# A change to a kernel

A Trainium2 kernel in Tile for eight cores. Each change is traced through the code before it is run; then its result is given, and at the end why.

## The inputs

From the reference program:

~~~python
D_MODEL = 2048
BATCH = 1
SEQ = 256
DEPTH = 1
CHUNK = 64
CONV_WIDTH = 1024
CONV_K = 3
HG_HEADS = 8
HG_DK = 128
HG_DV = 128
HG_WIDTH = HG_HEADS * HG_DK
HG_CHUNK = 16
ATT_HEADS = 8
ATT_DH = 128
ATT_WIDTH = ATT_HEADS * ATT_DH
ATT_LEFT_CHUNKS = 8
BAND = ATT_LEFT_CHUNKS + 1
MAX_REL_DIST = 256
D_FF = 4 * D_MODEL
PLE_DIM = 256
N_BRANCH = 3
EPS = 1e-6
LB_FLOOR = 1e-30
MASK_VALUE = -1e30
IN_COLS = 3 * CONV_WIDTH + 4 * HG_WIDTH + 3 * ATT_WIDTH + N_BRANCH * D_MODEL
kernel_name = "hybrid_gated_conv_hgrn2_chunkattn_encoder"
_drawn_inputs = setup_float32
def setup_float32(seed: int = 0) -> dict:
    key = jax.random.key(0)
    ks = jax.random.split(key, 20)
    f32 = jnp.float32
    def nrm(k, shape, scale):
        return jax.random.normal(k, shape, f32) * scale
    return {
        "x": nrm(ks[0], (BATCH, SEQ, D_MODEL), 1.0),
        "p": nrm(ks[1], (DEPTH, BATCH, SEQ, PLE_DIM), 1.0),
        "w_in": nrm(ks[2], (DEPTH, D_MODEL, IN_COLS), D_MODEL ** -0.5),
        "conv_w": nrm(ks[3], (DEPTH, CONV_K, CONV_WIDTH), CONV_K ** -0.5),
        "hg_lb_logits": nrm(ks[4], (DEPTH, HG_WIDTH), 0.5),
        "hg_norm_g": 1.0 + nrm(ks[5], (DEPTH, HG_DV), 0.02),
        "att_rel_bias": nrm(ks[6], (DEPTH, ATT_HEADS, 2 * MAX_REL_DIST + 1), 0.2),
        "w_branch": nrm(ks[7], (DEPTH, N_BRANCH, CONV_WIDTH, D_MODEL), CONV_WIDTH ** -0.5),
        "w_o": nrm(ks[8], (DEPTH, D_MODEL, D_MODEL), D_MODEL ** -0.5),
        "w_ff1": nrm(ks[9], (DEPTH, D_MODEL, D_FF), D_MODEL ** -0.5),
        "w_ff2": nrm(ks[10], (DEPTH, D_FF, D_MODEL), D_FF ** -0.5),
        "w_ple_in": nrm(ks[11], (DEPTH, PLE_DIM, D_MODEL), PLE_DIM ** -0.5),
        "w_ple_gate": nrm(ks[12], (DEPTH, D_MODEL, D_MODEL), D_MODEL ** -0.5),
        "g_mix": 1.0 + nrm(ks[13], (DEPTH, D_MODEL), 0.02),
        "g_ff": 1.0 + nrm(ks[14], (DEPTH, D_MODEL), 0.02),
        "g_ple": 1.0 + nrm(ks[15], (DEPTH, D_MODEL), 0.02),
        "g_final": 1.0 + nrm(ks[16], (D_MODEL,), 0.02),
    }
def setup_float32(seed=0):
    import zlib
    import numpy as np
    out = dict(_drawn_inputs(seed))
    spreads = {}
    factors = {'hg_norm_g': 8.0, 'att_rel_bias': 4.234, 'g_ff': 3.489, 'g_ple': 8.0, 'g_final': 2.904}
    for name, (base, spread) in spreads.items():
        noise = np.random.default_rng([zlib.crc32(name.encode()), seed]).standard_normal(out[name].shape)
        drawn = base * np.exp(spread * noise) if base else spread * noise
        out[name] = __import__('jax').numpy.asarray(drawn.astype(out[name].dtype))
    for name, factor in factors.items():
        out[name] = (out[name] * factor).astype(out[name].dtype)
    return out
def setup_inputs():
    return {k: jnp.asarray(v).astype(jnp.bfloat16) for k, v in setup_float32(0).items()}
~~~

## The kernel

This version passes the check below. Lines that stand in the diff are not repeated here, as marked.

~~~python
import ml_dtypes
import numpy as np
from concourse import bass, mybir
F32 = mybir.dt.float32
BF = mybir.dt.bfloat16
AF = mybir.ActivationFunctionType
OP = mybir.AluOpType
AX = mybir.AxisListType.X
GROUPS = [list(range(8))]
EPS = 1e-6
LOG_FLOOR = float(np.log(np.float32(1e-30)))
LN_SET = "natural_log_exp_and_others"
TANH_SET = "exp_and_others"
DEPTH_DMA = 3
def input_shard_spec():
    c = ("core_a", "core_b", "hbm")
    return {
# ... lines 18 to 24 stand in the diff
        "att_rel_bias": (None, c, None),
        "g_ff": (None, c),
        "g_ple": (None, c),
        "g_final": (c,),
    }
def _consts():
    s = np.arange(128)[:, None]
    t = np.arange(128)[None, :]
    blocks = [(s == t), np.ones((128, 128), bool)]
    for l in range(7):
        b = 1 << l
        blocks.append((s // (2 * b) == t // (2 * b)) & ((s // b) % 2 == 0) & ((t // b) % 2 == 1))
    blocks.append(s == t)
    blocks.append(s + t == 127)
    return np.concatenate([x.astype(ml_dtypes.bfloat16) for x in blocks], axis=1)
def kernel(tc, ins, outs):
    nc = tc.nc
    out = outs[0]
    PE, V, S, P = nc.tensor, nc.vector, nc.scalar, nc.gpsimd
    w_in = ins["w_in"]
    SPE, ACT, PEE, POOL = mybir.EngineType.SP, mybir.EngineType.Activation, mybir.EngineType.PE, mybir.EngineType.Pool
    with (
        tc.sbuf_pool(name="keep", bufs=1) as kp,
        tc.sbuf_pool(name="wts", bufs=16) as wp,
        tc.sbuf_pool(name="tmp", bufs=2) as tp,
        tc.psum_pool(name="pmm", bufs=5) as pm,
        tc.psum_pool(name="paux", bufs=3) as pa,
    ):
        def keep(shape, dt, name, tag=None):
            return kp.tile(shape, dt, name=name, tag=tag or name)
        def mm_tile(shape, dt=F32):
            return pm.tile(shape, dt, name="mm", tag="mm")
        def aux_tile(shape, dt=F32):
            return pa.tile(shape, dt, name="aux", tag="aux")
        stream = []
        def sync_dep(a, b):
            tc.add_manual_dep(
                a.ins, b.ins.name, mybir.DependencyInfo(mybir.DependencyClass.Sync, mybir.DependencyReason.DATA),
                reason="order",
            )
        def wload(dst, src, after=None):
            d = nc.sync.dma_start(out=dst, in_=src)
            if after is not None:
                sync_dep(d, after)
            if len(stream) >= DEPTH_DMA:
                sync_dep(d, stream[-DEPTH_DMA])
            stream.append(d)
# ... lines 72 to 91 stand in the diff
        vecs = keep([24, 128], BF, "vecs")
        eps = keep([128, 1], F32, "eps")
        V.memset(eps[:], EPS)
        nfl = keep([128, 1], F32, "nfl")
        V.memset(nfl[:], -LOG_FLOOR)
        one1 = keep([128, 1], F32, "one1")
        V.memset(one1[:], 1.0)
        ones_f = keep([128, 256], F32, "ones_f")
        V.memset(ones_f[:], 1.0)
        u = keep([128, 258], F32, "u")
        V.memset(u[:, 0:2], 0.0)
        cst = keep([128, 10 * 128], BF, "cst")
        ones = cst[:, 0:128]
        anti = cst[:, 9 * 128:10 * 128]
        mask = cst[:, 128:9 * 128].rearrange("p (l t) -> p l t", l=8)
        BT = keep([128, 256], BF, "BT")
        gfin = keep([128, 256], BF, "gfin")
        wpi = keep([128, 2, 256], BF, "wpi")
        pt_in = keep([128, 2, 256], BF, "pt_in")
        xo = keep([128, 2, 256], BF, "xo")
# ... lines 112 to 118 stand in the diff
                sem = sems.pop()
                inc = cc.remote_dma_broadcast_einops(dst, src, remote_sem=sem, **kw)
                cc.wait_inc(sem, inc, acquire=[acq])
            def gather(dst, src):
                bcast(dst, src, dst, repeat="R p f -> S p R f")
            def gather1(dst, src):
                bcast(dst.rearrange("p (r f) -> p r f", f=1), src, dst, repeat="R p f -> S p R f")
            S.preload_act_table_set(LN_SET)
            wload(xt[:, 0, :], ins["x"][0, 0:128, :])
            nc.sync.dma_start(out=ident[:], in_=cst_d[:, 0:128])
            nc.sync.dma_start(out=vecs[0:16, :], in_=ins["g_mix"][0, :].rearrange("(k p) -> k p", p=128))
            wload(xt[:, 1, :], ins["x"][0, 128:256, :])
            pid = nc.sync.partition_id()
            def load_head(n, g):
                v = wtile(128)
                wload(v, w_in[0, :, bass.ds(pid * 128 + g * 1024, 128)].rearrange("(k p) c -> p k c", p=128))
                W[n] = v
            def load_gate(b):
                base = 10240 + 2048 * b
                W["gate", b] = []
                for hk in range(2):
                    v = wtile(256)
# ... lines 141 to 174 stand in the diff
            for t in range(2):
                ss = tp.tile([128, 2], F32, name="ss")
                S.activation(jj[:, 0:NA], xt[:, t, 0:NA], AF.Square, accum_out=ss[:, 0:1])
                V.scalar_tensor_tensor(out=jj[:, NA:], in0=xt[:, t, NA:], scalar=1.0, in1=xt[:, t, NA:], op0=OP.mult, op1=OP.mult, accum_out=ss[:, 1:2])
                st = tp.tile([128, 1], F32, name="st")
                V.tensor_tensor(st[:], ss[:, 0:1], ss[:, 1:2], OP.add)
                S.activation(st[:], st[:], AF.Ln, bias=eps[:], scale=1.0 / 2048)
                r = tp.tile([128, 1], F32, name="r")
                S.activation(r[:], st[:], AF.Exp, scale=-0.5)
                dg = keep([128, 128], BF, f"dgx{t}")
                V.tensor_scalar(out=dg[:], in0=ident[:], scalar1=r[:], scalar2=None, op0=OP.mult)
                dgs.append(dg)
            for t in range(2):
                for q in range(4):
                    pt = (mm_tile if q % 2 else aux_tile)([128, 4, 128])
                    for k in range(4):
                        c = q * 4 + k
                        PE.matmul(pt[:, k, :], xt[:, t, c * 128:(c + 1) * 128], dgs[t][:], start=True, stop=True)
                    if q in (0, 2) or (t, q) == (1, 1):
                        V.tensor_tensor(xT[:, q * 4:(q + 1) * 4, t * 128:(t + 1) * 128], pt[:], gmf[:, q * 4:(q + 1) * 4].unsqueeze(2).to_broadcast([128, 4, 128]), OP.mult)
                    else:
                        for k in range(4):
                            c = q * 4 + k
                            S.activation(xT[:, c, t * 128:(t + 1) * 128], pt[:, k, :], AF.Copy, scale=gmf[:, c:c + 1])
            def proj_T(w):
                ps = mm_tile([128, 256])
# ... lines 201 to 214 stand in the diff
                for k in range(16):
                    PE.matmul(ps[:], W["gate", b][k // 8][:, k % 8, cb * 128:(cb + 1) * 128], xT[:, k, :], start=k == 0, stop=k == 15)
                return ps
            ps_z = proj_T(W["hf"])
            az = keep([128, 256], F32, "az")
            ls = keep([128, 256], F32, "ls")
            lk = keep([128, 256], F32, "lk")
            S.activation(az[:], ps_z[:], AF.Abs)
            S.activation(az[:], az[:], AF.Exp, scale=-1.0)
            S.activation(az[:], az[:], AF.Ln, bias=one1[:])
            V.scalar_tensor_tensor(out=ls[:], in0=ps_z[:], scalar=0.0, in1=az[:], op0=OP.min, op1=OP.subtract)
            V.tensor_tensor(lk[:], ls[:], ps_z[:], OP.subtract)
            kb = keep([128, 256], BF, "kb")
            S.activation(az[:], ls[:], AF.Abs, bias=nfl[:])
            S.activation(az[:], az[:], AF.Exp, scale=-1.0)
            S.activation(az[:], az[:], AF.Ln, bias=one1[:])
            S.activation(kb[:], lk[:], AF.Exp)
# ... lines 232 to 240 stand in the diff
            V.tensor_copy(vT[:], pv2[:])
            gff, gple, cw = vT[:, 16:18], vT[:, 18:20], vT[:, 20:23]
            ngh = keep([128, 1], F32, "ngh")
            V.tensor_scalar(out=ngh[:], in0=vT[:, 23:24], scalar1=0.5, scalar2=None, op0=OP.mult)
            D = keep([128, 8, 256], F32, "D", "rD")
            for l in range(8):
                b = 1 << l
                n = 256 // (2 * b)
# ... lines 249 to 272 stand in the diff
                Am = AM[:, t]
                for q4 in range(2):
                    psA = aux_tile([128, 4, 128])
                    for j in range(4):
                        l = q4 * 4 + j
                        if l < 7:
                            xx = X[:, l, t * 128:(t + 1) * 128]
                            PE.matmul(psA[:, j, :], xx, xx, start=True, stop=True)
                        else:
                            PE.matmul(psA[:, j, :], kb[:, t * 128:(t + 1) * 128], qb[:, t * 128:(t + 1) * 128], start=True, stop=True)
                    V.tensor_tensor(Am[:, q4 * 4:(q4 + 1) * 4, :], psA[:], mask[:, q4 * 4:(q4 + 1) * 4, :], OP.mult)
                V.tensor_tensor(Am[:, 0:4, :], Am[:, 0:4, :], Am[:, 4:8, :], OP.add)
                V.tensor_tensor(Am[:, 0:2, :], Am[:, 0:2, :], Am[:, 2:4, :], OP.add)
                A1 = keep([128, 128], BF, f"A{t}")
                V.tensor_tensor(A1[:], Am[:, 0, :], Am[:, 1, :], OP.add)
                As.append(A1)
            psx = aux_tile([128, 128])
# ... lines 290 to 298 stand in the diff
            PE.matmul(pso[:, 0:128], v[:, 0, :], As[0][:], start=True, stop=True)
            PE.matmul(pso[:, 128:256], v[:, 1, :], As[1][:], start=True, stop=False)
            PE.matmul(pso[:, 128:256], v[:, 0, :], Ax[:], start=False, stop=True)
            oc = keep([128, 256], F32, "oc")
            S.copy(oc[:], pso[:])
            osq = keep([128, 256], BF, "osq")
            V.tensor_tensor(osq[:], oc[:], oc[:], OP.mult)
            ps = gate_mm(1, 1)
            S.copy(gt[:, 1, 1, :], ps[:])
            psn = aux_tile([128, 256])
            PE.matmul(psn[:], ones, osq[:], start=True, stop=True)
            rs = keep([128, 256], F32, "rs")
            S.activation(rs[:], psn[:], AF.Ln, bias=eps[:], scale=1.0 / 128)
            S.activation(rs[:], rs[:], AF.Exp, scale=-0.5)
# ... lines 313 to 397 stand in the diff
                h1 = keep([128, 2, 128], F32, f"h1T{t}")
                hp = keep([128, 256], BF, f"hp{t}")
                sq = keep([128, 2, 128], BF, f"sq{t}")
# ... lines 401 to 433 stand in the diff
                for cb in range(2):
                    V.tensor_scalar(out=hg_[:, cb, :], in0=h1T[t][:, cb, :], scalar1=gple[:, cb:cb + 1], scalar2=None, op0=OP.mult)
                h1g.append(hg_)
            def sumsq(sq, dst, name):
                pss = aux_tile([128, 1])
                for cb in range(2):
                    PE.matmul(pss[:], sq[:, cb, :], ones[:, 0:1], start=cb == 0, stop=cb == 1)
                ssl = keep([128, 1], F32, name)
# ... lines 442 to 510 stand in the diff
                psh = aux_tile([128, 256])
                for cb in range(2):
                    PE.matmul(psh[:, cb * 128:(cb + 1) * 128], h2b[t][:, cb, :], ident[:], start=True, stop=True)
                h2n[t] = keep([128, 256], F32, f"h2n{t}", ("thg", "hgc")[t])
                h2g[t] = keep([128, 256], F32, f"h2g{t}", ("lk", "Gc")[t])
                V.tensor_tensor(h2g[t][:], psh[:], gfin[:], OP.mult)
                V.tensor_copy(h2n[t][:], psh[:])
            pls = []
            def ple_in():
                ptp = aux_tile([128, 2, 2, 128], BF)
                for kk in range(2):
                    for t in range(2):
                        PE.transpose(ptp[:, kk, t, :], pt_in[:, t, kk * 128:(kk + 1) * 128], ident[:])
                pT = keep([128, 2, 256], BF, "pT")
                V.tensor_copy(pT[:], ptp[:].rearrange("p k t c -> p k (t c)"))
                for t in range(2):
                    psp = aux_tile([128, 256])
                    for kk in range(2):
                        PE.matmul(psp[:], pT[:, kk, t * 128:(t + 1) * 128], wpi[:, kk, :], start=kk == 0, stop=kk == 1)
                    pl = keep([128, 256], F32, f"pls{t}", ("ccs", "cv")[t])
                    V.tensor_scalar(out=pl[:], in0=psp[:], scalar1=0.5, scalar2=None, op0=OP.mult)
                    pls.append(pl)
                    plg[t] = keep([128, 256], F32, f"plg{t}", ("az", "ls")[t])
                    V.tensor_tensor(plg[t][:], pl[:], gfin[:], OP.mult)
            def rnorm(src, name):
                s_ = keep([128, 1], F32, name)
                V.tensor_reduce(out=s_[:], in_=src, axis=AX, op=OP.add)
                S.activation(s_[:], s_[:], AF.Ln, bias=eps[:], scale=1.0 / 2048)
                S.activation(s_[:], s_[:], AF.Exp, scale=-0.5)
                return s_
            def ple_mm(t, cbs):
                if t not in psgs:
                    psgs[t] = mm_tile([128, 256])
                for cb in cbs:
                    for r in range(8):
                        k = r * 2 + cb
                        PE.matmul(psgs[t][:], h2ga[t][:, r, cb * 128:(cb + 1) * 128], W["pg"][k // 8][:, k % 8, :], start=cb == 0 and r == 0, stop=cb == 1 and r == 7)
            def ple_post(t):
                s2 = rnorm(ss2a[t][:], f"s2{t}")
                hr = tp.tile([128, 1], F32, name="hr")
                V.tensor_scalar(out=hr[:], in0=s2[:], scalar1=0.5, scalar2=None, op0=OP.mult)
                S.preload_act_table_set(TANH_SET)
                th = tp.tile([128, 256], F32, name="th")
                S.activation(th[:], psgs[t][:], AF.Tanh, scale=hr[:])
                S.preload_act_table_set(LN_SET)
                ta = tp.tile([128, 256], F32, name="ta")
                V.scalar_tensor_tensor(out=ta[:], in0=th[:], scalar=1.0, in1=plg[t][:], op0=OP.add, op1=OP.mult)
                h3p = keep([128, 256], BF, f"h3p{t}")
                V.tensor_tensor(h3p[:], ta[:], h2g[t][:], OP.add)
                gather(h3a[t][:], h3p[:])
                h3 = tp.tile([128, 256], F32, name="h3")
                V.scalar_tensor_tensor(out=h3[:], in0=th[:], scalar=1.0, in1=pls[t][:], op0=OP.add, op1=OP.mult)
                V.tensor_tensor(h3[:], h3[:], h2n[t][:], OP.add)
                ssl3 = keep([128, 1], F32, f"ssl3{t}")
                S.activation(th[:], h3[:], AF.Square, accum_out=ssl3[:])
                gather1(ss3a[t][:], ssl3[:])
            def final(t):
                s3 = rnorm(ss3a[t][:], f"s3{t}")
                h3f = h3a[t][:].rearrange("p r f -> p (r f)")
                c = 1408
                V.tensor_scalar(out=ots[:, t, 0:c], in0=h3f[:, 0:c], scalar1=s3[:], scalar2=None, op0=OP.mult)
# ... lines 572 to 587 stand in the diff
            ple_post(1)
            final(0)
            final(1)
~~~

## The check

Each version is built for the chip and then run in the instruction-level simulator with its race detector on. The run must end, and the outputs must be finite and agree with the reference within bounds. A version can fail by a data race, a semaphore race, a deadlock, NaN or inf, wrong values, a read of memory that it has not written, or a refusal by the build. The simulator fills memory that was never written with NaN and refuses most reads of bytes that still belong to an earlier tile. Tile gives a tile its slot at its first write; tiles of one tag take their slots in the order in which the code first writes them, while other ready work may be reordered; a deadlock over slots is found when the kernel is built. The race detector takes semaphore waits and drains, with what follows from them, as order. Queue order serves between TensorE's matmuls and transposes, except in the row-tile case below; on another engine it does not order a compute instruction's write after an earlier compute instruction's read, whatever the distance. It also counts as data races, when nothing orders them, two engines on one PSUM bank and 32-partition quadrant, reads included; two matmuls from different row tiles of one tiling mode into one bank and quadrant; and two Pool instructions in which different Q7 cores both read or both write the same 16 partitions, the cores being counted from each operand's start partition. A wait on an engine's compute instruction covers its earlier compute instructions. Most reads of SBUF or PSUM bytes last written under another tensor's name are refused, padding included.

## Change 1, to the kernel above

~~~diff
--- before.py
+++ after.py
@@ -18,7 +18,7 @@
         "w_branch": (None, None, None, c),
         "w_o": (None, None, c),
         "w_ff1": (None, None, c),
-        "w_ff2": (None, c, None),
+        "w_ff2": (None, None, c),
         "w_ple_in": (None, None, c),
         "w_ple_gate": (None, None, c),
         "conv_w": (None, None, c),
@@ -72,20 +72,21 @@
         def wtile(c):
             w = wp.tile([128, 2048], BF, name="w", tag="w")
             return w[:].rearrange("p (k c) -> p k c", c=c)
-        def load_cols(src, after=None):
-            v = wtile(256)
+        def load_cols(src, after=None, c=256):
+            v = wtile(c)
             wload(v, src.rearrange("(k p) c -> p k c", p=128), after)
             return v
         yga = [keep([128, 8, 256], BF, f"yga{i}") for i in range(3)]
-        mga = [keep([128, 8, 256], BF, f"mga{t}") for t in range(2)]
+        mgp = keep([128, 2, 8, 256], BF, "mga", "rM")
+        mga = [mgp[:, t] for t in range(2)]
         hga = [keep([128, 8, 256], BF, f"hga{t}") for t in range(2)]
         ssa = [keep([128, 8], F32, f"ssa{t}") for t in range(2)]
-        rcv = [keep([128, 8, 256], BF, f"rcv{t}") for t in range(2)]
+        rcv = keep([128, 8, 256], BF, "rcv")
         h2ga = [keep([128, 8, 256], BF, f"h2ga{t}") for t in range(2)]
         ss2a = [keep([128, 8], F32, f"ss2a{t}") for t in range(2)]
         h3a = [keep([128, 8, 256], BF, f"h3a{t}") for t in range(2)]
         ss3a = [keep([128, 8], F32, f"ss3a{t}") for t in range(2)]
-        shared = yga + mga + hga + ssa + rcv + h2ga + ss2a + h3a + ss3a
+        shared1 = [mgp[:], rcv[:]] + [x[:] for x in yga + hga + ssa]
         cst_d = nc.inline_tensor(_consts(), name="consts")
         xt = keep([128, 2, 2048], BF, "xt", "rA")
         ident = keep([128, 128], BF, "ident")
@@ -112,7 +113,7 @@
         W = {}
         with (
             tc.manual_schedule(engines={SPE, ACT, PEE, POOL}),
-            tc.collective(replica_groups=GROUPS, shared_outs=[s[:] for s in shared], sems=21) as cc,
+            tc.collective(replica_groups=GROUPS, shared_outs=shared1, sems=14) as cc,
         ):
             sems = list(cc.sems)
             def bcast(dst, src, acq, **kw):
@@ -141,34 +142,39 @@
                     wload(v, w_in[0, hk * 1024:(hk + 1) * 1024, bass.ds(pid * 256 + base, 256)].rearrange("(k p) c -> p k c", p=128))
                     W["gate", b].append(v)
             load_head("hf", 4)
-            load_head("hq", 3)
+            gcol = (pid + 1 + (pid + 5) // 8) * 1024
+            for p in range(2):
+                for j in range(4):
+                    W["grp", p, j] = load_cols(w_in[0, j * 512:(j + 1) * 512, bass.ds(gcol + p * 512, 512)], c=512)
             for lo, src in ((16, ins["g_ff"][0, :]), (18, ins["g_ple"][0, :])):
                 nc.sync.dma_start(out=vecs[lo:lo + 2, :], in_=src.rearrange("(k p) -> k p", p=128))
             nc.sync.dma_start(out=vecs[20:23, :], in_=ins["conv_w"][0, :, :])
             nc.sync.dma_start(out=vecs[23:24, :], in_=ins["hg_norm_g"][0, :].rearrange("(o p) -> o p", o=1))
             load_gate(2)
-            load_head("hi", 5)
-            load_head("hg", 6)
             wload(cst[:], cst_d[:, 128:1408])
-            load_head("aq", 7)
-            load_head("ak", 8)
-            load_gate(1)
             rb_ap = ins["att_rel_bias"][0, 0, :]
             nc.sync.dma_start(out=BT[:], in_=bass.AP(tensor=rb_ap.tensor, offset=rb_ap.offset + 129, ap=[[1, 128], [1, 256]]))
-            load_head("av", 9)
+            load_head("cb", 0)
+            load_gate(1)
             load_gate(0)
-            load_head("cc", 1)
-            load_head("ch", 2)
-            load_head("cb", 0)
             for b in (2, 1, 0):
                 W["br", b] = load_cols(ins["w_branch"][0, b, :, :])
             W["o"] = [load_cols(ins["w_o"][0, i * 1024:(i + 1) * 1024, :]) for i in range(2)]
             nc.sync.dma_start(out=xo[:], in_=ins["x"][0, :, bass.ds(pid * 256, 256)].rearrange("(t p) c -> p t c", p=128))
+            for q in range(4):
+                for kh in range(2):
+                    W["f1", q, kh] = load_cols(ins["w_ff1"][0, kh * 1024:(kh + 1) * 1024, q * 256:(q + 1) * 256])
+            for r in range(8):
+                W["f2", r] = load_cols(ins["w_ff2"][0, r * 1024:(r + 1) * 1024, :])
+            nc.sync.dma_start(out=wpi[:], in_=ins["w_ple_in"][0, :, :].rearrange("(k p) c -> p k c", p=128))
+            nc.sync.dma_start(out=pt_in[:], in_=ins["p"][0, 0, :, :].rearrange("(t p) c -> p t c", p=128))
+            nc.sync.dma_start(out=gfin[:], in_=ins["g_final"][:].rearrange("(o c) -> o c", o=1).to_broadcast([128, 256]))
+            W["pg"] = [load_cols(ins["w_ple_gate"][0, i * 1024:(i + 1) * 1024, :]) for i in range(2)]
             pv = aux_tile([128, 16], BF)
             PE.transpose(pv[:], vecs[0:16, :], ident[0:16, 0:16])
             gmf = keep([128, 16], F32, "gmf")
             V.tensor_copy(gmf[:], pv[:])
-            xT = keep([128, 16, 256], BF, "xT")
+            xT = keep([128, 16, 256], BF, "xT", "rX")
             jj = keep([128, 2048], BF, "junk", "rB")
             dgs = []
             NA = 1152
@@ -201,14 +207,6 @@
                 for k in range(16):
                     PE.matmul(ps[:], w[:, k, :], xT[:, k, :], start=k == 0, stop=k == 15)
                 return ps
-            def proj_N(w, name):
-                v = keep([128, 2, 128], BF, name)
-                ps = mm_tile([128, 2, 128])
-                for t in range(2):
-                    for k in range(16):
-                        PE.matmul(ps[:, t, :], xT[:, k, t * 128:(t + 1) * 128], w[:, k, :], start=k == 0, stop=k == 15)
-                S.copy(v[:], ps[:])
-                return v
             gt = keep([128, 3, 2, 256], F32, "gt")
             def gate_mm(b, cb):
                 ps = mm_tile([128, 256])
@@ -232,9 +230,19 @@
             V.scalar_tensor_tensor(out=az[:], in0=ls[:], scalar=LOG_FLOOR, in1=az[:], op0=OP.max, op1=OP.add)
             Gc = keep([128, 256], F32, "Gc")
             V.tensor_tensor_scan(Gc[:], ones_f[:], az[:], 0.0, OP.mult, OP.add)
-            ps_q = proj_T(W["hq"])
-            qb = keep([128, 256], BF, "qb")
-            S.copy(qb[:], ps_q[:])
+            snd0 = keep([128, 8, 256], BF, "snd0", "rB")
+            for p in range(2):
+                pss = [mm_tile([128, 256]) for _ in range(4)]
+                for k in range(16):
+                    for d in range(4):
+                        PE.matmul(pss[d][:], W["grp", p, k // 4][:, k % 4, d * 128:(d + 1) * 128], xT[:, k, :], start=k == 0, stop=k == 15)
+                for d in range(4):
+                    if d % 2:
+                        S.copy(snd0[:, p * 4 + d, :], pss[d][:])
+                    else:
+                        V.tensor_copy(snd0[:, p * 4 + d, :], pss[d][:])
+            bcast(rcv[:], snd0[:].rearrange("p r t -> p (r t)"), rcv[:], rearrange="R p (S f) -> S p R f")
+            r_cc, r_ch, qb, r_hi, r_hg, r_aq, r_ak, r_av = [rcv[:, i, :] for i in range(8)]
             pv2 = aux_tile([128, 24], BF)
             PE.transpose(pv2[:], vecs[:], ident[0:24, 0:24])
             vT = keep([128, 24], F32, "vT")
@@ -249,24 +257,31 @@
                 gv = Gc[:].rearrange("p (n b) -> p n b", b=2 * b)
                 V.tensor_tensor(D[:, l, :].rearrange("p (n b) -> p n b", b=2 * b), gv, gv[:, :, b - 1:b].to_broadcast([128, n, 2 * b]), OP.subtract)
             V.scalar_tensor_tensor(out=D[:], in0=D[:], scalar=-1.0, in1=D[:], op0=OP.mult, op1=OP.min)
+            EX = keep([128, 2, 8, 256], BF, "EX", "rA")
+            E, X = EX[:, 0], EX[:, 1]
+            S.activation(E, D[:], AF.Exp)
+            def x_side(side, m):
+                for l in range(8):
+                    b = 1 << l
+                    sp = lambda a: a.rearrange("p (n two b) -> p n two b", two=2, b=b)[:, :, side, :]
+                    V.tensor_tensor(sp(X[:, l, :]), sp(E[:, l, :]), sp(m), OP.mult)
+            x_side(0, kb[:])
             for cb in range(2):
                 ps = gate_mm(2, cb)
                 S.copy(gt[:, 2, cb, :], ps[:])
-            EX = keep([128, 2, 8, 256], BF, "EX", "rA")
-            E, X = EX[:, 0], EX[:, 1]
-            S.activation(E, D[:], AF.Exp)
-            for l in range(8):
-                b = 1 << l
-                sp = lambda a: a.rearrange("p (n two b) -> p n two b", two=2, b=b)
-                for side, m in ((0, kb), (1, qb)):
-                    V.tensor_tensor(sp(X[:, l, :])[:, :, side, :], sp(E[:, l, :])[:, :, side, :], sp(m[:])[:, :, side, :], OP.mult)
-            v = proj_N(W["hi"], "v")
-            ps_hg = proj_T(W["hg"])
-            hgc = keep([128, 256], F32, "hgc")
-            S.copy(hgc[:], ps_hg[:])
-            ps_aq = proj_T(W["aq"])
+            ps_cb = proj_T(W["cb"])
+            cbs = keep([128, 256], F32, "ccs")
+            V.tensor_copy(cbs[:], ps_cb[:])
+            x_side(1, qb)
             qT = keep([128, 256], BF, "qT")
-            S.mul(qT[:], ps_aq[:], 128.0 ** -0.5)
+            V.tensor_scalar(out=qT[:], in0=r_aq, scalar1=128.0 ** -0.5, scalar2=None, op0=OP.mult)
+            pvt = aux_tile([128, 4, 128], BF)
+            for n, src in enumerate((r_hi, r_av)):
+                for t in range(2):
+                    PE.transpose(pvt[:, n * 2 + t, :], src[:, t * 128:(t + 1) * 128], ident[:])
+            vv = keep([128, 4, 128], BF, "vv")
+            S.copy(vv[:], pvt[:])
+            v, v2 = vv[:, 0:2], vv[:, 2:4]
             As = []
             AM = keep([128, 2, 8, 128], BF, "AM", "rB")
             for t in range(2):
@@ -290,9 +305,33 @@
             PE.matmul(psx[:], X[:, 7, 0:128], X[:, 7, 128:256], start=True, stop=True)
             Ax = keep([128, 128], BF, "Ax")
             S.copy(Ax[:], psx[:])
-            ps_ak = proj_T(W["ak"])
-            kT = keep([128, 256], BF, "kT")
-            S.copy(kT[:], ps_ak[:])
+            V.tensor_tensor(u[:, 2:258], r_cc, r_ch, OP.mult)
+            cv = keep([128, 256], F32, "cv")
+            V.tensor_scalar(out=cv[:], in0=u[:, 0:256], scalar1=cw[:, 0:1], scalar2=None, op0=OP.mult)
+            V.scalar_tensor_tensor(out=cv[:], in0=u[:, 1:257], scalar=cw[:, 1:2], in1=cv[:], op0=OP.mult, op1=OP.add)
+            V.scalar_tensor_tensor(out=cv[:], in0=u[:, 2:258], scalar=cw[:, 2:3], in1=cv[:], op0=OP.mult, op1=OP.add)
+            ycv = keep([128, 256], BF, "ycv")
+            V.tensor_tensor(ycv[:], cv[:], cbs[:], OP.mult)
+            gather(yga[0][:], ycv[:])
+            V.memset(BT[0:64, 0:64], -1e30)
+            sums = keep([128, 2], F32, "sums")
+            Pn = []
+            for t in range(2):
+                n = 128 * (t + 1)
+                pss = aux_tile([128, n])
+                PE.matmul(pss[:], qT[:, t * 128:(t + 1) * 128], r_ak[:, 0:n], start=True, stop=False)
+                if t == 1:
+                    PE.matmul(pss[:, 0:128], BT[:, 128:256], anti, start=False, stop=False)
+                PE.matmul(pss[:, n - 128:n], BT[:, 0:128], anti, start=False, stop=True)
+                nm = tp.tile([128, 1], F32, name="nm")
+                V.tensor_reduce(out=nm[:], in_=pss[:], axis=AX, op=OP.max, negate=True)
+                pe = tp.tile([128, 256], F32, name="pexp")
+                S.activation(pe[:, 0:n], pss[:], AF.Exp, bias=nm[:], accum_out=sums[:, t:t + 1])
+                ri = tp.tile([128, 1], F32, name="ri")
+                V.reciprocal(ri[:], sums[:, t:t + 1])
+                pn = keep([128, n], BF, f"pn{t}")
+                V.tensor_scalar(out=pn[:], in0=pe[:, 0:n], scalar1=ri[:], scalar2=None, op0=OP.mult)
+                Pn.append(pn)
             ps = gate_mm(1, 0)
             S.copy(gt[:, 1, 0, :], ps[:])
             pso = aux_tile([128, 256])
@@ -313,85 +352,54 @@
             V.tensor_tensor(oc[:], oc[:], rs[:], OP.mult)
             S.preload_act_table_set(TANH_SET)
             thg = keep([128, 256], F32, "thg")
-            S.activation(thg[:], hgc[:], AF.Tanh, scale=0.5)
-            V.scalar_tensor_tensor(out=thg[:], in0=thg[:], scalar=1.0, in1=hgc[:], op0=OP.add, op1=OP.mult)
+            S.activation(thg[:], r_hg, AF.Tanh, scale=0.5)
+            V.scalar_tensor_tensor(out=thg[:], in0=thg[:], scalar=1.0, in1=r_hg, op0=OP.add, op1=OP.mult)
             yhg = keep([128, 256], BF, "yhg")
             V.scalar_tensor_tensor(out=yhg[:], in0=oc[:], scalar=ngh[:], in1=thg[:], op0=OP.mult, op1=OP.mult)
             gather(yga[1][:], yhg[:])
-            S.activation(gt[:, 1], gt[:, 1], AF.Tanh, scale=0.5)
-            S.activation(gt[:, 2], gt[:, 2], AF.Tanh, scale=0.5)
-            V.memset(BT[0:64, 0:64], -1e30)
-            v2 = proj_N(W["av"], "v2")
-            sums = keep([128, 2], F32, "sums")
-            Pn = []
-            for t in range(2):
-                n = 128 * (t + 1)
-                pss = aux_tile([128, n])
-                PE.matmul(pss[:], qT[:, t * 128:(t + 1) * 128], kT[:, 0:n], start=True, stop=False)
-                if t == 1:
-                    PE.matmul(pss[:, 0:128], BT[:, 128:256], anti, start=False, stop=False)
-                PE.matmul(pss[:, n - 128:n], BT[:, 0:128], anti, start=False, stop=True)
-                nm = tp.tile([128, 1], F32, name="nm")
-                V.tensor_reduce(out=nm[:], in_=pss[:], axis=AX, op=OP.max, negate=True)
-                pe = tp.tile([128, 256], F32, name="pexp")
-                S.activation(pe[:, 0:n], pss[:], AF.Exp, bias=nm[:], accum_out=sums[:, t:t + 1])
-                ri = tp.tile([128, 1], F32, name="ri")
-                V.reciprocal(ri[:], sums[:, t:t + 1])
-                pn = keep([128, n], BF, f"pn{t}")
-                V.tensor_scalar(out=pn[:], in0=pe[:, 0:n], scalar1=ri[:], scalar2=None, op0=OP.mult)
-                Pn.append(pn)
-            ps = gate_mm(0, 0)
-            S.activation(gt[:, 0, 0, :], ps[:], AF.Tanh, scale=0.5)
             ppt = aux_tile([128, 3, 128], BF)
             PE.transpose(ppt[:, 0, :], Pn[0][:], ident[:])
             PE.transpose(ppt[:, 1, :], Pn[1][:, 0:128], ident[:])
             PE.transpose(ppt[:, 2, :], Pn[1][:, 128:256], ident[:])
             PT = keep([128, 3, 128], BF, "PT")
             V.tensor_copy(PT[:], ppt[:])
-            ps = gate_mm(0, 1)
-            S.activation(gt[:, 0, 1, :], ps[:], AF.Tanh, scale=0.5)
+            ps = gate_mm(0, 0)
+            S.activation(gt[:, 0, 0, :], ps[:], AF.Tanh, scale=0.5)
             psy = aux_tile([128, 256])
             PE.matmul(psy[:, 0:128], v2[:, 0, :], PT[:, 0, :], start=True, stop=True)
             PE.matmul(psy[:, 128:256], v2[:, 0, :], PT[:, 1, :], start=True, stop=False)
             PE.matmul(psy[:, 128:256], v2[:, 1, :], PT[:, 2, :], start=False, stop=True)
             yatt = keep([128, 256], BF, "yatt")
-            S.copy(yatt[:], psy[:])
+            V.tensor_copy(yatt[:], psy[:])
             gather(yga[2][:], yatt[:])
-            ps_cc = proj_T(W["cc"])
-            ccs = keep([128, 256], F32, "ccs")
-            S.copy(ccs[:], ps_cc[:])
-            ps_ch = proj_T(W["ch"])
-            V.tensor_tensor(u[:, 2:258], ccs[:], ps_ch[:], OP.mult)
-            cv = keep([128, 256], F32, "cv")
-            V.tensor_scalar(out=cv[:], in0=u[:, 0:256], scalar1=cw[:, 0:1], scalar2=None, op0=OP.mult)
-            V.scalar_tensor_tensor(out=cv[:], in0=u[:, 1:257], scalar=cw[:, 1:2], in1=cv[:], op0=OP.mult, op1=OP.add)
-            V.scalar_tensor_tensor(out=cv[:], in0=u[:, 2:258], scalar=cw[:, 2:3], in1=cv[:], op0=OP.mult, op1=OP.add)
-            ps_cb = proj_T(W["cb"])
-            ycv = keep([128, 256], BF, "ycv")
-            V.tensor_tensor(ycv[:], cv[:], ps_cb[:], OP.mult)
-            gather(yga[0][:], ycv[:])
+            S.activation(gt[:, 1], gt[:, 1], AF.Tanh, scale=0.5)
+            S.activation(gt[:, 2], gt[:, 2], AF.Tanh, scale=0.5)
+            ps = gate_mm(0, 1)
+            S.activation(gt[:, 0, 1, :], ps[:], AF.Tanh, scale=0.5)
             mts = keep([128, 2, 2, 256], F32, "mts", "rB")
             mt = {1: mts[:, 0], 2: mts[:, 1]}
-            for b in (2, 1):
+            BO = (0, 1, 2)
+            for n, b in enumerate(BO[:2]):
                 ps = mm_tile([128, 2, 256])
                 for cb in range(2):
                     for k in range(8):
                         PE.matmul(ps[:, cb, :], W["br", b][:, k, cb * 128:(cb + 1) * 128], yga[b][:, k, :], start=k == 0, stop=k == 7)
-                V.scalar_tensor_tensor(out=mt[b], in0=gt[:, b], scalar=1.0, in1=ps[:], op0=OP.add, op1=OP.mult)
+                V.scalar_tensor_tensor(out=mt[n + 1], in0=gt[:, b], scalar=1.0, in1=ps[:], op0=OP.add, op1=OP.mult)
             V.tensor_tensor(mt[1], mt[1], mt[2], OP.add)
             V.tensor_scalar(out=mt[1], in0=mt[1], scalar1=0.5, scalar2=None, op0=OP.mult)
             marks = []
+            b = BO[2]
             for t in range(2):
                 tt = slice(t * 128, (t + 1) * 128)
+                m = keep([128, 2, 128], BF, f"mg{t}")
                 ps = mm_tile([128, 2, 128])
                 for cb in range(2):
                     for k in range(8):
-                        PE.matmul(ps[:, cb, :], W["br", 0][:, k, cb * 128:(cb + 1) * 128], yga[0][:, k, tt], start=k == 0, stop=k == 7)
-                tb = tp.tile([128, 2, 128], F32, name="tb")
-                V.scalar_tensor_tensor(out=tb[:], in0=gt[:, 0, :, tt], scalar=1.0, in1=ps[:], op0=OP.add, op1=OP.mult)
-                m = keep([128, 2, 128], BF, f"mg{t}")
-                marks.append(V.scalar_tensor_tensor(out=m[:], in0=tb[:], scalar=0.5, in1=mt[1][:, :, tt], op0=OP.mult, op1=OP.add))
-                gather(mga[t][:], m[:].rearrange("p c t -> p (c t)"))
+                        PE.matmul(ps[:, cb, :], W["br", b][:, k, cb * 128:(cb + 1) * 128], yga[b][:, k, tt], start=k == 0, stop=k == 7)
+                    tb = tp.tile([128, 128], F32, name="tb")
+                    V.scalar_tensor_tensor(out=tb[:], in0=gt[:, b, cb, tt], scalar=1.0, in1=ps[:, cb, :], op0=OP.add, op1=OP.mult)
+                    marks.append(V.scalar_tensor_tensor(out=m[:, cb, :], in0=tb[:], scalar=0.5, in1=mt[1][:, cb, tt], op0=OP.mult, op1=OP.add))
+                    gather(mga[t][:, :, cb * 128:(cb + 1) * 128], m[:, cb, :])
             h1T = []
             sqs = []
             for t in range(2):
@@ -401,33 +409,15 @@
                 ps = mm_tile([128, 2, 128])
                 for cb in range(2):
                     PE.matmul(ps[:, cb, :], xo[:, t, cb * 128:(cb + 1) * 128], ident[:], start=True, stop=False)
-                    for k in range(16):
-                        PE.matmul(ps[:, cb, :], W["o"][k // 8][:, k % 8, cb * 128:(cb + 1) * 128], mga[t][:, k // 2, (k % 2) * 128:(k % 2 + 1) * 128], start=False, stop=k == 15)
-                for cb in range(2):
-                    mk = V.tensor_scalar(out=hp[:, cb * 128:(cb + 1) * 128], in0=ps[:, cb, :], scalar1=gff[:, cb:cb + 1], scalar2=None, op0=OP.mult)
-                marks.append(mk)
-                gather(hga[t][:], hp[:])
+                    for n in range(16):
+                        k = (n % 8) * 2 + n // 8
+                        PE.matmul(ps[:, cb, :], W["o"][k // 8][:, k % 8, cb * 128:(cb + 1) * 128], mga[t][:, k // 2, (k % 2) * 128:(k % 2 + 1) * 128], start=False, stop=n == 15)
+                    V.tensor_scalar(out=hp[:, cb * 128:(cb + 1) * 128], in0=ps[:, cb, :], scalar1=gff[:, cb:cb + 1], scalar2=None, op0=OP.mult)
+                    gather(hga[t][:, :, cb * 128:(cb + 1) * 128], hp[:, cb * 128:(cb + 1) * 128])
                 S.copy(h1[:], ps[:])
                 V.tensor_tensor(sq[:], h1[:], h1[:], OP.mult)
                 h1T.append(h1)
                 sqs.append(sq)
-            def load_f1(q, kh, after=None):
-                W["f1", q, kh] = load_cols(ins["w_ff1"][0, kh * 1024:(kh + 1) * 1024, q * 256:(q + 1) * 256], after)
-            load_f1(0, 0, marks[0])
-            load_f1(0, 1, marks[1])
-            load_f1(1, 0, marks[2])
-            load_f1(1, 1, marks[3])
-            for q in (2, 3):
-                for kh in range(2):
-                    load_f1(q, kh)
-            for k in range(8):
-                v = wtile(2048)
-                wload(v[:, 0, :], ins["w_ff2"][0, k * 128:(k + 1) * 128, :])
-                W["f2", k] = v[:, 0, :]
-            nc.sync.dma_start(out=wpi[:], in_=ins["w_ple_in"][0, :, :].rearrange("(k p) c -> p k c", p=128))
-            nc.sync.dma_start(out=pt_in[:], in_=ins["p"][0, 0, :, :].rearrange("(t p) c -> p t c", p=128))
-            nc.sync.dma_start(out=gfin[:], in_=ins["g_final"][:].rearrange("(o c) -> o c", o=1).to_broadcast([128, 256]))
-            W["pg"] = [load_cols(ins["w_ple_gate"][0, i * 1024:(i + 1) * 1024, :]) for i in range(2)]
             h1g = []
             for t in range(2):
                 hg_ = keep([128, 2, 128], F32, f"h1g{t}", ("oc", "rs")[t])
@@ -442,69 +432,66 @@
                 V.tensor_copy(ssl[:], pss[:])
                 gather1(dst, ssl[:])
             sumsq(sqs[0], ssa[0][:], "ssl0")
+            sumsq(sqs[1], ssa[1][:], "ssl1")
+            aga = [
+                [keep([128, 2, 8, 256], BF, "aga00", "rX"), keep([128, 2, 8, 256], BF, "aga01", "rA")],
+                [keep([128, 2, 8, 256], BF, "aga10", "rD"), keep([128, 2, 8, 256], BF, "aga11")],
+            ]
+            shared2 = [x[:] for x in aga[0] + aga[1] + h2ga + ss2a + h3a + ss3a]
+        with (
+            tc.manual_schedule(engines={SPE, ACT, PEE, POOL}),
+            tc.collective(replica_groups=GROUPS, shared_outs=shared2, sems=18) as cc,
+        ):
+            sems = list(cc.sems)
             rl = keep([128, 4, 2, 128], F32, "rl", "rB")
-            snds = keep([128, 2, 2048], BF, "snd", "rA")
-            ots = keep([128, 2, 2048], BF, "ot", "rD")
-            acts = [keep([128, 8, 128], BF, f"act{t}") for t in range(2)]
-            for n, (t, q) in enumerate([(0, 0), (0, 1), (1, 0), (1, 1), (0, 2), (0, 3), (1, 2), (1, 3)]):
+            ots = keep([128, 2, 2048], BF, "ot", "rM")
+            acts = [keep([128, 4, 256], BF, f"act{t}") for t in range(2)]
+            def ff1(t, q):
                 ps = mm_tile([128, 2, 128])
                 for f in range(2):
-                    for k in range(16):
-                        PE.matmul(ps[:, f, :], W["f1", q, k // 8][:, k % 8, f * 128:(f + 1) * 128], hga[t][:, k // 2, (k % 2) * 128:(k % 2 + 1) * 128], start=k == 0, stop=k == 15)
-                S.activation(rl[:, n % 4], ps[:], AF.Relu)
-                V.tensor_tensor(acts[t][:, q * 2:(q + 1) * 2, :], rl[:, n % 4], ps[:], OP.mult)
-                if n == 2:
-                    sumsq(sqs[1], ssa[1][:], "ssl1")
-            R2s = []
-            for t in range(2):
-                R2 = keep([128, 1], F32, f"R2{t}")
-                V.tensor_reduce(out=R2[:], in_=ssa[t][:], axis=AX, op=OP.add)
-                V.tensor_scalar(out=R2[:], in0=R2[:], scalar1=1.0 / 2048, scalar2=EPS, op0=OP.mult, op1=OP.add)
+                    for n in range(16):
+                        k = (n % 8) * 2 + n // 8
+                        PE.matmul(ps[:, f, :], W["f1", q, k // 8][:, k % 8, f * 128:(f + 1) * 128], hga[t][:, k // 2, (k % 2) * 128:(k % 2 + 1) * 128], start=n == 0, stop=n == 15)
+                r_ = rl[:, (t * 4 + q) % 4]
+                S.activation(r_, ps[:], AF.Relu)
+                V.tensor_tensor(acts[t][:, q, :], r_.rearrange("p f t -> p (f t)"), ps[:].rearrange("p f t -> p (f t)"), OP.mult)
+                gather(aga[t][q // 2][:, q % 2], acts[t][:, q, :])
+            for t in range(2):
+                for q in range(4):
+                    ff1(t, q)
+            R2b = []
+            def r2_bcast(t):
+                sst = tp.tile([128, 1], F32, name="sst")
+                V.tensor_reduce(out=sst[:], in_=ssa[t][:], axis=AX, op=OP.add)
+                dg = tp.tile([128, 128], F32, name="dg")
+                V.tensor_scalar(out=dg[:], in0=ident[:], scalar1=sst[:], scalar2=None, op0=OP.mult)
+                psR = aux_tile([128, 128])
+                PE.matmul(psR[:], ones_f[:, 0:128], dg[:], start=True, stop=True)
+                R2 = keep([128, 128], F32, f"R2{t}")
+                V.tensor_scalar(out=R2[:], in0=psR[:], scalar1=1.0 / 2048, scalar2=EPS, op0=OP.mult, op1=OP.add)
                 V.reciprocal(R2[:], R2[:])
-                R2s.append(R2)
-            def evac(dst, ps, t, c):
-                if c % 2:
-                    V.tensor_scalar(out=dst, in0=ps, scalar1=R2s[t][:], scalar2=None, op0=OP.mult)
-                else:
-                    S.activation(dst, ps, AF.Copy, scale=R2s[t][:])
-            def ff2_whole(t):
-                for c in range(4):
-                    ps = mm_tile([128, 512])
-                    for k in range(8):
-                        PE.matmul(ps[:], acts[t][:, k, :], W["f2", k][:, c * 512:(c + 1) * 512], start=k == 0, stop=k == 7)
-                    evac(snds[:, t, c * 512:(c + 1) * 512], ps[:], t, c)
-                bcast(rcv[t][:], snds[:, t, :], rcv[t][:], rearrange="R p (S f) -> S p R f")
-            def ff2_part(t, cb):
-                for c in range(2):
-                    ps = mm_tile([128, 4, 128])
-                    for k in range(8):
-                        rhs = W["f2", k].rearrange("p (r b f) -> p r b f", r=8, b=2)[:, c * 4:(c + 1) * 4, cb, :]
-                        PE.matmul(ps[:], acts[t][:, k, :], rhs, start=k == 0, stop=k == 7)
-                    o = cb * 1024 + c * 512
-                    evac(snds[:, t, o:o + 512], ps[:].rearrange("p r f -> p (r f)"), t, c)
-                dst = rcv[t][:, :, cb * 128:(cb + 1) * 128]
-                bcast(dst, snds[:, t, cb * 1024:(cb + 1) * 1024], dst, rearrange="R p (S f) -> S p R f")
+                R2b.append(R2)
             h2T, h2b, sq2, h2p = {}, {}, {}, {}
             for t in range(2):
                 h2T[t] = keep([128, 2, 128], F32, f"h2T{t}")
                 h2b[t] = keep([128, 2, 128], BF, f"h2b{t}")
                 sq2[t] = keep([128, 2, 128], BF, f"sq2{t}")
                 h2p[t] = keep([128, 2, 128], BF, f"h2p{t}")
-            def h2_sum(t, cbs):
-                pcs = aux_tile([128, 2, 128])
-                for cb in cbs:
+            def ff2(t, cb):
+                ps = mm_tile([128, 128])
+                n = 0
+                for q in range(4):
                     for r in range(8):
-                        PE.matmul(pcs[:, cb, :], rcv[t][:, r, cb * 128:(cb + 1) * 128], ident[:], start=r == 0, stop=r == 7)
-                sl = slice(cbs[0], cbs[-1] + 1)
-                for cb in cbs:
-                    V.scalar_tensor_tensor(out=h2p[t][:, cb, :], in0=pcs[:, cb, :], scalar=gple[:, cb:cb + 1], in1=h1g[t][:, cb, :], op0=OP.mult, op1=OP.add)
-                if len(cbs) == 2:
-                    gather(h2ga[t][:], h2p[t][:].rearrange("p c t -> p (c t)"))
-                else:
-                    gather(h2ga[t][:, :, cbs[0] * 128:(cbs[0] + 1) * 128], h2p[t][:, cbs[0], :])
-                V.tensor_tensor(h2T[t][:, sl], pcs[:, sl], h1T[t][:, sl], OP.add)
-                V.tensor_tensor(sq2[t][:, sl], h2T[t][:, sl], h2T[t][:, sl], OP.mult)
-                V.tensor_copy(h2b[t][:, sl], h2T[t][:, sl])
+                        for f in range(2):
+                            PE.matmul(ps[:], W["f2", r][:, q * 2 + f, cb * 128:(cb + 1) * 128], aga[t][q // 2][:, q % 2, r, f * 128:(f + 1) * 128], start=n == 0, stop=n == 63)
+                            n += 1
+                tmp = tp.tile([128, 128], F32, name="tb")
+                V.tensor_tensor(tmp[:], ps[:], R2b[t][:], OP.mult)
+                V.scalar_tensor_tensor(out=h2p[t][:, cb, :], in0=tmp[:], scalar=gple[:, cb:cb + 1], in1=h1g[t][:, cb, :], op0=OP.mult, op1=OP.add)
+                gather(h2ga[t][:, :, cb * 128:(cb + 1) * 128], h2p[t][:, cb, :])
+                V.tensor_tensor(h2T[t][:, cb, :], tmp[:], h1T[t][:, cb, :], OP.add)
+                V.tensor_tensor(sq2[t][:, cb, :], h2T[t][:, cb, :], h2T[t][:, cb, :], OP.mult)
+                V.tensor_copy(h2b[t][:, cb, :], h2T[t][:, cb, :])
             h2n, h2g, plg, psgs = {}, {}, {}, {}
             def h2_back(t):
                 sumsq(sq2[t], ss2a[t][:], f"ssl2{t}")
@@ -572,16 +559,16 @@
                 nc.sync.dma_start(out=out[0, t * 128:(t + 1) * 128, 0:c], in_=ots[:, t, 0:c])
                 S.activation(ots[:, t, c:], h3f[:, c:], AF.Copy, scale=s3[:])
                 S.dma_start(out=out[0, t * 128:(t + 1) * 128, c:], in_=ots[:, t, c:])
-            ff2_whole(0)
-            ff2_part(1, 0)
+            r2_bcast(0)
+            r2_bcast(1)
             ple_in()
-            h2_sum(0, (0, 1))
-            ff2_part(1, 1)
+            ff2(0, 0)
+            ff2(0, 1)
+            ff2(1, 0)
             S.preload_act_table_set(LN_SET)
             h2_back(0)
-            h2_sum(1, (0,))
+            ff2(1, 1)
             ple_mm(0, (0, 1))
-            h2_sum(1, (1,))
             h2_back(1)
             ple_post(0)
             ple_mm(1, (0, 1))
~~~

### Trace

1. The hunks, in order.
   - Spec: `w_ff2` becomes column sharded.
   - `load_cols` gains `c`. The `mga` pair becomes views of one tile `mgp` (tag `rM`), `rcv` becomes one tile, and `shared1` is the first collective's list with `sems=14`.
   - Loads: `hq`, `hi`, `hg`, `aq`, `ak`, `av`, `cc`, `ch` go. Eight `grp` tiles come, and all f1, f2 and pg loads move up. `xT` gets tag `rX`.
   - `proj_N` goes. `snd0` (tag `rB`) and its broadcast into `rcv` replace the projections.
   - `EX` and `x_side`, `cbs`, `qT`, `vv` are rebuilt. Convolution and attention scores move up. The branch order is now 0, 1, 2, with half gathers of `mga` and `hga`.
   - A second collective (`sems=18`) gathers activations into `aga` (tags `rX`, `rA`, `rD` and a new one). `ff2` contracts all 8192 rows locally, and `ots` moves to `rM`.
   - Tail order: `r2_bcast`, `ple_in`, `ff2`, then the norms.

2. Does `gcol = (pid + 1 + (pid + 5) // 8) * 1024` pick the right group? For pid 0, 1, 2 the quotient is 0, giving groups 1, 2, 3 (cc, ch, hq). For pid 3 it is 8 // 8 = 1, giving 5 (hi), and pid 7 gives 7 + 1 + 1 = 9 (av). The unpacking `r_cc, r_ch, qb, r_hi, r_hg, r_aq, r_ak, r_av` has the same order. The last read ends at 9216 + 512 + 512 = 10240, where the gates begin.

3. Is the group projection indexed correctly? `W["grp", p, j]` holds rows j*512 as four blocks of 512 columns. `k // 4, k % 4` gives row block k: k = 0 is (0, 0), k = 7 is (1, 3), k = 15 is (3, 3). Output `p * 4 + d` is head 0 to 7. The broadcast sends slice S of 256 tokens to core S at index R, and core S owns head S through `pid * 128`. Values match.

4. PSUM for that loop: `ps_z` plus four `pss` fill the five `mm` slots. At p = 1 the first matmul needs `ps_z` or a p = 0 tile released. Those readers are ACT and Vector instructions emitted earlier, and none waits on p = 1. The four accumulation groups sit in four banks, so no `start` clears another group's bits.

5. Are the semaphore counts right? First collective: `rcv` 1, `yga` 3, `mga` 2 × 2 = 4, `hga` 4, `ssa` 2, which totals 14. Second: `aga` 8, `h2ga` 4, `ss2a` 2, `h3a` 2, `ss3a` 2, which totals 18. Each `sems.pop()` finds one. `bcast` takes `cc` and `sems` from the enclosing function, so `sems = list(cc.sems)` renews them. Every second-phase destination is in `shared2`.

6. Weight slots. Tiles in order: hf 1, grp 2–9, gate2 10–11, cb 12, gate1 13–14, gate0 15–16, br 17–19, o 20–21, f1 22–29, f2 30–37, pg 38–39. Sixteen slots exist. br2 waits for one early release (hf), and f2[7] needs 21 releases, the last being o. PE reaches all of these without a later load, since br and o themselves need only hf and grp slots.

7. Could pg close a cycle? At the end of the first block 8 f1 + 8 f2 tiles fill all slots, so pg0 and pg1 wait for f1 releases. These come in the second block, after `ff1(1, 0)`. `ff1` needs `hga` and f1 tiles, both earlier. The only SP instructions printed behind pg are the output stores, and `ple_mm` comes after `ff1` on PE. A cycle would need the second collective's entry or the first's exit to wait on SP's queue. No printed line does; what those contexts emit is not printed. This stays a risk, not a finding.

8. Does reuse of shared tags overtake readers? `rX`: `xT` is last read by `gate_mm(0, 1)`. `rA`: `xt` then `EX`, last read by the `X` matmuls. `rD`: `D`, last read by the `Exp` into `E`. All precede the second `with`, and `aga` is listed in `shared2`, so peers write through that collective. `ots` follows `mgp`, whose last readers are the `W["o"]` matmuls. First writes are in code order.

9. `rB` goes `jj`, `snd0`, `AM`, `mts`, `rl`. `snd0` is a broadcast source that `AM` later overwrites, a new kind of reuse. Does the write wait until the DMA has read it? The broadcast is an access of the tile `snd0`, so its release follows that access, and `AM` cannot take the slot before the release. The wait itself is generated and is not printed.

10. Space. Large changes: `aga11` +8192, `rcv` −4096, `qb` and `kT` −1024, the two `R2` tiles now 512 each (+1016), `dg` +1024, `tb` −1024. Growth is about 4 KiB. The large items sum to roughly 154 KB and the rest to about 30 KB, well below the 208 KiB usable that the Trainium skill gives for SBUF.

11. Attention and values. `pvt` is [128,4,128] bf16, 1 KiB, in one bank. Transposing `r_hi[:, t]` gives tokens on partitions, as `proj_N` did. `r_ak[:, 0:n]` replaces `kT`, also bf16. `x_side(0, kb[:])` and `x_side(1, qb)` together cover both halves for every l, so all of `X` is written before its matmuls. The extra bf16 rounding of cc, ch, hg and aq is small.

12. Activation tables: the moved `Exp` now runs under `LN_SET`, which the Trainium skill says holds both exp and ln. `thg` and the gate `Tanh` come after `preload_act_table_set(TANH_SET)`. `rnorm` comes after the later `LN_SET` preload. Consistent.

13. Halved accumulation. With n = 0, 7, 8, 15, `k = (n % 8) * 2 + n // 8` gives 0, 14, 1, 15, a permutation of 16 that uses the cb 0 halves first. The same formula serves f1 with `start=n == 0`. `hp` cb 0 is read while cb 1 will be written in the same bank. Tile serializes two engines on one bank, and cb 0's group is already complete when cb 1's first matmul clears the bits.

14. `ff2`. `W["f2", r][:, q * 2 + f]` is global row r*1024 + q*256 + f*128, which matches core r's `w_ff1` shard and `acts[t][:, q, f*128:]`. n runs 0 to 63 with `stop=n == 63`: 4 × 8 × 2 = 64. Output is channels by tokens, so the scale must lie along tokens.

15. `r2_bcast`: `dg` is diagonal in `sst`, and the ones matmul gives sst[j] in every row, both operands fp32. Then 1/(mean + eps) is formed in `R2`. `tmp = ps * R2` has one PSUM input. `h2p` uses `h1g` and `h2T` uses `h1T`, as before. `ssa` is acquired in the first block.

16. Forecast. Arithmetic, indices, semaphore counts, first writes and space all close. The riskiest new access is the pg load, whose slot is freed only in the second block. It closes on the printed order, because f1's last readers in `ff1(t, q)` depend on nothing behind pg on SP. What remains is the unseen edge between the two collectives, which would show as a deadlock. Next is `AM` over the broadcast source `snd0`. The expected result is a pass.

Verdict before the run: it passes the check (chance of passing: 66 in 100).

### Result

The version was refused by the build.

~~~text
ValueError: Not enough space for pool "tmp" with 10.4375 kb per partition, max_allocated=0 in MemoryType.SB. There was 10.25 kb per partition left
Pool allocated at kernel.py:58
~~~

## Trying a fix

The message sets the need of "tmp", 10.4375 kb, against 10.25 kb left: 192 bytes short. With bufs=2 and padding to 32 bytes, `pexp`, `th`, `ta`, `h3` take 8192 bytes, `tb` and `dg` 2048, and `ss`, `st`, `r`, `nm`, `ri`, `sst`, `hr` 448: 10688 bytes, exactly 10.4375 kb. The change adds 4032 bytes net to "keep" (`aga11` +8192, `rcv` -4096, `qb` and `kT` -1024, both `R2` +960) and 64 to "tmp" (`dg` +1024, `sst` +64, `tb` -1024). Step 10 saw the growth but rounded the rest, so it missed the limit. A repair must free 192 bytes. `dg = tp.tile([128, 128], F32, name="dg")` has the shape and dtype of `tb`, and its life ends before `ff2` needs `tb`; sharing that tag frees 1024 bytes and keeps the design.

~~~diff
--- before.py
+++ after.py
@@ -464,5 +464,5 @@
                 sst = tp.tile([128, 1], F32, name="sst")
                 V.tensor_reduce(out=sst[:], in_=ssa[t][:], axis=AX, op=OP.add)
-                dg = tp.tile([128, 128], F32, name="dg")
+                dg = tp.tile([128, 128], F32, name="dg", tag="tb")
                 V.tensor_scalar(out=dg[:], in0=ident[:], scalar1=sst[:], scalar2=None, op0=OP.mult)
                 psR = aux_tile([128, 128])
~~~

"tmp" falls to 9664 bytes, 9.4375 kb, below the 10.25 kb left. Tag `tb` is first written by the merge loop, then by both `r2_bcast` calls, then by `ff2`. Each `dg` is released by its ones matmul, which PE issues before `ff2`, so sharing should add no cycle. The main remaining risk is a deadlock the space error hid: the pg loads in the first block wait for f1 slots freed only in the second. Chance of passing: 66 in 100.

The patched version passed the check.

The patched version passed, so sharing `tb` freed enough room, and the feared deadlock over the pg loads did not appear; it was not run on a chip. The patch cures the fault. It gives up separate slots: `ff2`'s first `tmp` writes must wait for the ones matmuls that read `dg`. The first waits for that result anyway through `R2b[0]`, and both matmuls stand ahead of `ff2` on PE. `tmp` keeps 832 bytes to spare.

## Why change 1 failed

Without `offset=`, each tag of an SBUF pool takes its largest tile, rounded up to 32 bytes, times `bufs`, and the three SBUF pools share one total. Tags therefore cost space even when their tiles never live together. Only slack protected these lines before: the passing kernel had 3904 bytes to spare, and the change adds 4096 over `keep` and `tmp`.

On a chip. The build refuses this version, so no program exists and nothing reaches a chip.

The trace in hindsight. Step 10 went wrong: "The large items sum to roughly 154 KB and the rest to about 30 KB, well below the 208 KiB usable". It found the growth of about 4 KiB, then estimated the total without listing the tiles. The tiles were all printed. With 32-byte rounding and one slot per tag, `keep` comes to 136800 bytes and `wts` to 16 × 4096 = 65536; with `tmp` the sum is 213024. The 208 KiB that the Trainium skill gives after the DMA scratch is 212992, so even that round figure is exceeded by 32 bytes. The room that the message implies is 160 bytes less than it. Step 10 was about 29 KB short. It also omitted `sst` and gave `R2` as +1016, where rounding makes it +960.

Step 16 repeated the error: its "space all close" rests on step 10, so its forecast of a pass falls with it.

Step 7 kept the pg load as a risk and step 16 called it the riskiest new access. The refusal says nothing on it, but the patched version keeps those loads in place and passed, so no deadlock came of it.

To carry over. When a change adds a tag or widens the largest tile of one in any SBUF pool, add every tag of every SBUF pool in bytes, with 32-byte rounding and `bufs`, against the room left. Growth of 4 KiB is not small until the slack is known.
